# A change to a kernel

A Trainium2 kernel in Tile. Each change is traced through the code before it is run; then its result is given, and at the end why.

## The inputs

From the reference program:

~~~python
D_MODEL = 1024
BATCH = 1
SEQ = 256
DEPTH = 1
CHUNK = 64
RET_HEADS = 4
RET_DK = 128
RET_DV = 256
RET_QK_WIDTH = RET_HEADS * RET_DK
RET_V_WIDTH = RET_HEADS * RET_DV
LRU_WIDTH = 1024
LRU_BLOCKS = 4
LRU_BLOCK = LRU_WIDTH // LRU_BLOCKS
LRU_CONV = 4
LRU_C = 8.0
LRU_MIN_RAD = 0.9
LRU_MAX_RAD = 0.999
D_FF = 3 * D_MODEL
FFN_CONV = 3
ROPE_BASE = 10000.0
RMS_EPS = 1e-6
GN_EPS = 1e-6
IN_SIZES = (RET_QK_WIDTH, RET_QK_WIDTH, RET_V_WIDTH, RET_V_WIDTH,
            LRU_WIDTH, LRU_WIDTH, D_MODEL, D_MODEL)
D_IN = sum(IN_SIZES)
SPLIT_POINTS = tuple(sum(IN_SIZES[:i + 1]) for i in range(len(IN_SIZES) - 1))
DEPTH_2 = 2
D_MIX = D_MODEL
GLA_HEADS = 4
GLA_DV = 64
GLA_DK = GLA_DV // 2
GLA_GATE_RANK = 16
GLA_TAU = 16.0
GLA_CHUNK = 64
CONV_CH = D_MIX // 4
CONV_WIDTH = 31
SWA_Q_HEADS = 8
SWA_KV_HEADS = 2
SWA_HEAD_DIM = 64
SWA_WINDOW = 128
SWA_BLOCK = 128
D_FF_2 = 2816
LN_EPS = 1e-5
_drawn_inputs = setup_inputs
def setup_inputs(seed=0):
    out = dict(first_inputs(seed))
    for name, value in second_inputs(seed + 1).items():
        if name != "x":
            out[name + "_2"] = value
    return out
def setup_inputs(seed=0):
    import zlib
    import numpy as np
    out = dict(_drawn_inputs(seed))
    spreads = {}
    factors = {'merge_gate_b': 8.0,
     'ret_gn_w': 4.042,
     'lru_b_r': 52.164,
     'lru_b_i': 29.375,
     'ffn_conv_b': 2.881,
     'conv_ln_b_2': 3.617,
     'lru_conv_b': 3.187,
     'norm2_w': 2.786}
    for name, (base, spread) in spreads.items():
        noise = np.random.default_rng([zlib.crc32(name.encode()), seed]).standard_normal(out[name].shape)
        drawn = base * np.exp(spread * noise) if base else spread * noise
        out[name] = __import__('jax').numpy.asarray(drawn.astype(out[name].dtype))
    for name, factor in factors.items():
        out[name] = (out[name] * factor).astype(out[name].dtype)
    return out
~~~

## The kernel

This version passes the check below. Parts that the changes do not touch are left out, as marked.

~~~python
import numpy as np
from contextlib import ExitStack
import concourse.bass as bass
import concourse.tile as tile
from concourse import mybir
from concourse._compat import with_exitstack
F32 = mybir.dt.float32
F32R = mybir.dt.float32r
I32 = mybir.dt.int32
U8 = mybir.dt.uint8
AF = mybir.ActivationFunctionType
ALU = mybir.AluOpType
AX = mybir.AxisListType
PSUM = bass.MemoryType.PSUM
D = 1024
T = 256
KT = 8
NL = 2
FF1 = 24
FF2 = 22
RH = 4
CW = 31
GROUPS = (2, 1)
NJ = sum(GROUPS)
DEFER = 6
TAPS = (4, 8, 10)
LEVELS = (64, 32, 16, 8, 4, 2, 1)
def _col_layout():
    at, out = 0, {}
    def put(name, n):
        nonlocal at
        out[name] = at
        at += n
    for n in ("n0", "n1", "n2", "g02", "g04", "n3", "g12", "g14"):
        put(n, 8)
    put("mb0", 8); put("mb1", 8); put("gnw", 8)
    put("lcw", 32); put("lcb", 8); put("lbr", 8); put("lbi", 8); put("lam", 8)
    put("fcw", 72); put("fcb", 24)
    for l in range(NL):
# ... lines 40 to 42 left out
def _cst_layout():
    at, out = 0, {}
    def put(name, n):
        nonlocal at
        out[name] = at
        at += n
    put("ident", 128); put("ones", 128); put("invf", 1); put("sgn", 1); put("chunk", 256)
    put("nd", 256)
    return out, at
COLS, NCOLS = _col_layout()
CST, NCST = _cst_layout()
def _ffn_order(ff):
    out = [("up", NJ), ("up", NJ + 1)] + [("down", j) for j in range(NJ)]
    for j in range(NJ + 2, ff):
        out += [("up", j), ("down", j - 2)]
    return out + [("down", ff - 2), ("down", ff - 1)]
@with_exitstack
def build(ctx, tc, I, out):
    nc = tc.nc
    V, S, P, TE = nc.vector, nc.scalar, nc.gpsimd, nc.tensor
    cp = ctx.enter_context(tc.tile_pool(name="cp", bufs=1))
    wp = ctx.enter_context(tc.tile_pool(name="wp", bufs=1))
    ap_ = ctx.enter_context(tc.tile_pool(name="ap", bufs=1))
    pm = ctx.enter_context(tc.tile_pool(name="pm", bufs=4, space=PSUM))
    pa = ctx.enter_context(tc.tile_pool(name="pa", bufs=4, space=PSUM))
    ctx.enter_context(tc.manual_schedule())
    uid = [0]
    def nm(p):
        uid[0] += 1
        return f"{p}{uid[0]}"
    def sb(tag, shape, dt=F32, bufs=1):
        return ap_.tile(list(shape), dt, tag=tag, name=nm(tag), bufs=bufs)
    def s1(shape=(128, T), dt=F32):
        return sb("s1", shape, dt, bufs=8)
    def s2(shape=(128, 2, T), dt=F32):
        return sb("s2", shape, dt, bufs=4)
    def s4(shape=(128, D), dt=F32):
        return sb("s4", shape, dt, bufs=2)
    def big(dt=F32, shape=(128, KT, T)):
        return sb("b8", shape, dt, bufs=16)
    def tiny(w=8):
        return sb("tiny", (128, 8), bufs=32)[:, :w]
    def bank():
        return pm.tile([128, 512], F32, tag="mm", name=nm("mm"))
    def acc_tile():
        return pa.tile([128, 512], F32, tag="acc", name=nm("acc"))
    panels, todo, ready = [], [], []
    ahead = [6]
    def plan(src, widths, plain=False):
        panels.append((src, widths, plain))
    def load():
        if panels:
            src, widths, plain = panels.pop(0)
            if plain:
                t = big(shape=(128, 2048))
            else:
                t = wp.tile([128, 2048], F32, tag="raw", name=nm("raw"), bufs=3)
            nc.sync.dma_start(t[:, : sum(widths)], src)
            a = 0
            for n, w in enumerate(widths):
                todo.append((t, a, w, n + 1 == len(widths), plain))
                a += w
    def split():
        t, a, n, end, plain = todo.pop(0)
        if plain:
            ready.append((t[:, a : a + n],))
        else:
            u = big(F32R, (128, 2, 1024))
            S.copy(u[:, 0, :n], t[:, a : a + n])
            V.tensor_tensor(u[:, 1, :n], t[:, a : a + n], u[:, 0, :n].bitcast(F32), ALU.subtract)
            ready.append((u[:, 0, :], u[:, 1, :]))
        if end:
            load()
    chores = []
    def pump(n):
        while todo and n and len(ready) <= ahead[0]:
            split()
            n -= 1
    def get(more=True):
        if not ready:
            split()
        if more:
            pump(2)
        if chores:
            chores.pop(0)()
        return ready.pop(0)
    def flush():
        while chores:
            chores.pop(0)()
    def mm3(ps, parts, start=True, stop=True):
        n = len(parts)
        for i, (sh, sl, mh, ml) in enumerate(parts):
            TE.matmul(ps, sh, mh, start=start and i == 0, stop=False)
            TE.matmul(ps, sh, ml, start=False, stop=False)
            TE.matmul(ps, sl, mh, start=False, stop=stop and i == n - 1)
    def proj_t(ps, unit, A, half=None):
        wh, wl = unit
        ah, al = A
        ks = range(KT) if half is None else range(4 * half, 4 * half + 4)
        mm3(ps, [(wh[:, k * 128 : k * 128 + 128], wl[:, k * 128 : k * 128 + 128], ah[:, k, :], al[:, k, :])
                 for k in ks], start=half != 1, stop=half != 0)
    def proj_tok(ps, us, A, tt, width, per=2):
        ts = slice(tt * 128, tt * 128 + 128)
        mm3(ps[:, :width], [(A[0][:, k, ts], A[1][:, k, ts],
                             us[k // per][0][:, (k % per) * width : (k % per) * width + width],
                             us[k // per][1][:, (k % per) * width : (k % per) * width + width]) for k in range(KT)])
    def down(acc, unit, k, nk, mh, ml, tts=(0, 1)):
        for tt in tts:
            for c in range(2):
                if len(unit) == 1:
                    TE.matmul(acc[tt][c], mh[:, tt * 128 : tt * 128 + 128], unit[0][:, c * 512 : c * 512 + 512],
                              start=k == 0, stop=k == nk - 1)
                    continue
                wh, wl = unit
                mm3(acc[tt][c],
                    [(mh[:, tt * 128 : tt * 128 + 128], ml[:, tt * 128 : tt * 128 + 128],
                      wh[:, c * 512 : c * 512 + 512], wl[:, c * 512 : c * 512 + 512])],
                    start=k == 0, stop=k == nk - 1)
    def hilo(hi, lo, src):
        S.copy(hi, src)
        V.tensor_tensor(lo, src, hi.bitcast(F32), ALU.subtract)
    def hidden():
        h = sb("hh", (128, 2, T), F32R, bufs=9)
        return h[:, 0, :], h[:, 1, :]
    def hidden():
        h = sb("hh", (128, 2, T), F32R, bufs=7)
        return h[:, 0, :], h[:, 1, :]
    def load_set(f):
        S.activation(tiny(1), ones[:, 0:1], f)
    def pair(ps):
        return ps.rearrange("p (a b) -> p a b", b=T)
    cst = cp.tile([128, NCST], F32, tag="cst", name="cst")
    cols = cp.tile([128, NCOLS], F32, tag="cols", name="cols")
    msk = cp.tile([128, 8, 128], U8, tag="msk", name="msk")
    ident = cst[:, CST["ident"] : CST["ident"] + 128]
    ones = cst[:, CST["ones"] : CST["ones"] + 128]
    X = [None, None]
    def load_x(q):
        t = big(shape=(128, 2, D))
        for tt in range(2):
            q[tt].dma_start(t[:, tt, :], I["x"][tt * 128 : tt * 128 + 128, :])
        X[:] = [t[:, tt, :] for tt in range(2)]
    def row(i):
        b = sb("row", [128, D])
        nc.sync.dma_start(b, I["rows"][i : i + 1, :].to_broadcast([128, D]))
        return b
    def col(name, i=0):
        a = COLS[name] + i
        return cols[:, a : a + 1]
    def rsq(v, w=1, scale=1.0):
        q, t, o = tiny(w), tiny(w), tiny(w)
        def sq(q):
            if w == 1:
                V.scalar_tensor_tensor(t, q, v, q, ALU.mult, ALU.mult)
            else:
                V.tensor_tensor(t, q, q, ALU.mult)
                V.tensor_tensor(t, t, v, ALU.mult)
        V.tensor_scalar(q.bitcast(I32), v.bitcast(I32), -0.5, 1597463007.0, ALU.mult, ALU.add)
        sq(q)
        V.scalar_tensor_tensor(t, t, -10.0 / 3, t, ALU.add, ALU.mult)
        V.scalar_tensor_tensor(q, t, 5.0, q, ALU.add, ALU.mult)
        sq(q)
        V.tensor_scalar(t, t, -27.0 / 1024 * scale, 9.0 / 16 * scale, ALU.mult, ALU.add)
        V.tensor_tensor(o, t, q, ALU.mult)
        return o
    halves = (slice(0, 512), slice(512, 1024))
    def half_sums(src, junk):
        ss = tiny(2)
        for c, cs in enumerate(halves):
            S.activation(junk[:, cs], src[:, cs], AF.Square, accum_out=ss[:, c : c + 1])
        return ss
    def rms(ss, post=1.0):
        v = tiny(1)
        V.scalar_tensor_tensor(v, ss[:, 0:1], D * 1e-6, ss[:, 1:2], ALU.add, ALU.add)
        return rsq(v, 1, 32.0 * post)
    class Step:
        def __init__(self, post, rw, fin, wn):
            self.post, self.wn = post, wn
            self.rw = row(rw) if rw is not None else None
            self.rf = row(fin) if fin is not None else None
            self.r2 = [None, None]
            self.A = None
        def update(self, acc, tt):
            x, h, u = X[tt], acc[tt], s4()
            if self.post is not None:
                ss = tiny(2)
                for c, cs in enumerate(halves):
                    S.activation(u[:, cs], h[c], AF.Square, accum_out=ss[:, c : c + 1])
                    V.tensor_tensor(u[:, cs], h[c], self.rw[:, cs], ALU.mult)
                r = rms(ss, self.post)
                for cs in halves:
                    V.scalar_tensor_tensor(x[:, cs], u[:, cs], r, x[:, cs], ALU.mult, ALU.add)
            else:
                for c, cs in enumerate(halves):
                    V.tensor_tensor(x[:, cs], x[:, cs], h[c], ALU.add)
            if self.rf is not None:
                r = rms(half_sums(x, u))
                for cs in halves:
                    V.scalar_tensor_tensor(x[:, cs], x[:, cs], r, self.rf[:, cs], ALU.mult, ALU.mult)
            if self.wn is None:
                for cs in halves:
                    nc.sync.dma_start(out[tt * 128 : tt * 128 + 128, cs], x[:, cs])
        def turn(self, tt):
            if self.wn is None:
                return
            if self.A is None:
                self.A = big(F32R), big(F32R)
            ts = slice(tt * 128, tt * 128 + 128)
            for c in range(2):
                ps = bank()
                for k in range(4):
                    a = (4 * c + k) * 128
                    TE.transpose(ps[:, k * 128 : k * 128 + 128], X[tt][:, a : a + 128], ident)
                for part in range(2):
                    for k in range(4):
                        p, g = ps[:, k * 128 : k * 128 + 128], col(self.wn, 4 * c + k)
                        hi, lo = self.A[0][:, 4 * c + k, ts], self.A[1][:, 4 * c + k, ts]
                        if part == 0:
                            S.activation(hi, p, AF.Copy, scale=g)
                        else:
                            V.scalar_tensor_tensor(lo, p, g, hi.bitcast(F32), ALU.mult, ALU.subtract)
        def norm(self, tt):
            if self.wn is not None:
                self.r2[tt] = rms(half_sums(X[tt], s4()))
            if self.wn is not None and tt:
                self.dg = s1((128, 2, 128))
                for i in range(2):
                    V.tensor_scalar(self.dg[:, i, :], ident, self.r2[i], None, ALU.mult)
        def spread(self):
            ps = bank()
            for i in range(2):
                TE.matmul(ps[:, i * 128 : i * 128 + 128], ones, self.dg[:, i, :], start=True, stop=True)
            self.R = sb("R", (128, T), bufs=3)
            S.copy(self.R, ps[:, :T])
        def R2(self):
            return self.R.unsqueeze(1).to_broadcast([128, 2, T])
    def downs(step, nk, items, defer):
        acc = [[acc_tile() for _ in range(2)] for _ in range(2)]
        late = []
        for k, (unit, mh, ml) in enumerate(items):
            if k < nk - defer:
                down(acc, unit, k, nk, mh, ml)
            else:
                late.append((unit, k, nk, mh, ml, (1,)))
                if k + 1 == nk and defer > 2:
                    down(acc, *late.pop(0))
                down(acc, unit, k, nk, mh, ml, (0,))
        flush()
        pump(2)
        step.update(acc, 0)
        for x in late[:-2]:
            down(acc, *x)
        step.turn(0)
        for x in late[-2:]:
            down(acc, *x)
        step.update(acc, 1)
    win = I["w_in"]
    two = [1024, 1024]
    for c in (0, 1024):
        plan(win[0][:, c : c + 1024], [1024])
    for n in range(1, 6):
        plan(win[n], two)
        if n > 1:
            plan(I["lru_w"][n - 2], [1024])
    for n in [*range(6, 16), *range(20, 28), *range(16, 20)]:
        plan(win[n], two)
    def plan_all(src):
        for n in range(src.shape[0]):
            plan(src[n], two)
    plan_all(I["w_ro"])
    plan_all(I["ffn1"])
    for l in range(NL):
        plan_all(I["ffn2"][l, 0])
        wm = I["wmix"][l]
        a = 0
        for widths in ([800, 800], [800, 800], two, two, two, two, [1024], two, two):
            plan(wm[:, a : a + sum(widths)], widths)
            a += sum(widths)
        for n in range(4):
            plan(I["wout2"][l, n], two, n in (1, 2))
        plan_all(I["ffn2"][l, 1])
    nc.scalar.dma_start(ident, I["cst"][:, :128])
    nc.scalar.dma_start(cols[:, :8], I["cols"][:, :8])
    load_x([nc.sync, nc.sync])
    for _ in range(3):
        load()
    pos_i = s1(dt=I32)
    nc.scalar.dma_start(pos_i, I["positions"].to_broadcast([128, T]))
    nc.scalar.dma_start(cst[:, 128:], I["cst"][:, 128:])
    nc.scalar.dma_start(cols[:, 8:], I["cols"][:, 8:])
    mskf = s4((128, 8, 128))
    nc.scalar.dma_start(mskf, I["msk"].rearrange("p (a b) -> p a b", b=128))
    P.tensor_copy(msk, mskf)
    step = Step(None, None, None, "n0")
    step.turn(0)
    step.turn(1)
    split()
    step.norm(0)
    step.norm(1)
    A = step.A
    sp8 = cp.tile([128, 8], F32, tag="sp8", name="sp8")
    nsp8 = cp.tile([128, 8], F32, tag="nsp8", name="nsp8")
    xc, rg, ig = big(), big(), big()
    XH, XL = big(F32R), big(F32R)
    def lru_gates(n):
        gh, gl = get()
        for g, (dst, b) in enumerate(((rg, "lbr"), (ig, "lbi"))):
            ps = bank()
            for i in range(2):
                at = [g * 512 + k * 256 + i * 128 for k in range(2)]
                mm3(ps[:, i * T : i * T + T],
                    [(gh[:, a : a + 128], gl[:, a : a + 128], XH[:, 2 * n + k, :], XL[:, 2 * n + k, :]) for k, a in enumerate(at)])
            for i in range(2):
                m = 2 * n + i
                S.activation(dst[:, m, :], ps[:, i * T : i * T + T], AF.Sigmoid, bias=col(b, m))
    ahead[0] = 3
    def proj2(A):
        ps = bank()
        for i in range(2):
            proj_t(ps[:, i * T : i * T + T], get(), A)
        return ps
    ang, nn, nc_ = s1(), s1(), s1()
    P.tensor_copy(ang, pos_i)
    P.tensor_scalar(ang, ang, cst[:, CST["invf"] : CST["invf"] + 1], None, ALU.mult)
    P.tensor_scalar(nn, ang, float(1 / (2 * np.pi)), 12582912.0, ALU.mult, ALU.add)
    P.tensor_scalar(nn, nn, 12582912.0, None, ALU.subtract)
    for c in (6.28125, 0.0019350051879882812, 3.019915981956753e-07):
        P.tensor_scalar(nc_, nn, -c, None, ALU.mult)
        P.tensor_tensor(ang, nc_, ang, ALU.add)
    P.tensor_scalar(ang, ang, 3.1415925, -3.1415925, ALU.min, ALU.max)
    sinT, cosT = sb("R", (128, T), bufs=3), sb("R", (128, T), bufs=3)
    def tables():
        S.activation(sinT, ang, AF.Sin, scale=cst[:, CST["sgn"] : CST["sgn"] + 1])
        S.activation(nn, ang, AF.Abs)
        V.tensor_scalar(nn, nn, -1.0, float(np.pi / 2), ALU.mult, ALU.add)
        S.activation(cosT, nn, AF.Sin)
        V.tensor_tensor(sinT, sinT, step.R, ALU.mult)
        V.tensor_tensor(cosT, cosT, step.R, ALU.mult)
    for n in range(4):
        ps = proj2(A)
        if n == 0:
            step.spread()
        xr = s2()
        V.tensor_tensor(xr, pair(ps), step.R2(), ALU.mult)
        def conv(n=n, xr=xr):
            ms = [(2 * n + i, xr[:, i, :]) for i in range(2)]
            for m, p in ms:
                S.activation(xc[:, m, :], p, AF.Identity, bias=col("lcb", m), scale=col("lcw", 24 + m))
            for k in range(1, 4):
                for m, p in ms:
                    V.scalar_tensor_tensor(xc[:, m, k:], p[:, : T - k], col("lcw", (3 - k) * 8 + m), xc[:, m, k:], ALU.mult, ALU.add)
            S.copy(XH[:, 2 * n : 2 * n + 2, :], xc[:, 2 * n : 2 * n + 2, :])
        def low(n=n):
            a = slice(2 * n, 2 * n + 2)
            V.tensor_tensor(XL[:, a, :], xc[:, a, :], XH[:, a, :].bitcast(F32), ALU.subtract)
        chores += [conv, low]
        if n == 0:
            chores.append(tables)
        if n > 1:
            lru_gates(n - 2)
    qk = big()
    ret = big(shape=(128, 2048))
    nc.scalar.dma_start(ret[:, : RH * 384], I["ret"])
    for n in range(4):
        ps = proj2(A)
        if n < 2:
            lru_gates(n + 2)
        def rotate(ps=ps, n=n):
            sw = s2()
            p3 = pair(ps)
            S.copy(sw[0:64], p3[64:128])
            S.copy(sw[64:128], p3[0:64])
            dst = qk[:, 2 * n : 2 * n + 2, :]
            V.tensor_tensor(dst, p3, cosT.unsqueeze(1).to_broadcast([128, 2, T]), ALU.mult)
            V.tensor_tensor(sw, sw, sinT.unsqueeze(1).to_broadcast([128, 2, T]), ALU.mult)
            V.tensor_tensor(dst, dst, sw, ALU.add)
        chores.append(rotate)
    v = big(shape=(128, 2, D))
    sg = big(shape=(128, 2, D))
    def tok(dst, c, f):
        us = [get() for _ in range(4)]
        for tt in range(2):
            ps = bank()
            proj_tok(ps, us, A, tt, 512)
            S.activation(dst[:, tt, c * 512 : c * 512 + 512], ps, f, scale=step.r2[tt])
    tok(v, 0, AF.Copy)
    flush()
    lam = cols[:, COLS["lam"] : COLS["lam"] + 8]
    e, s, sS, pp = tiny(), tiny(), tiny(), tiny()
    S.activation(e, lam, AF.Abs)
    S.activation(e, e, AF.Exp, scale=-1.0)
    V.tensor_scalar(s, e, 2.0, None, ALU.add)
    V.reciprocal(s, s)
    V.tensor_tensor(s, s, e, ALU.mult)
    V.tensor_tensor(sS, s, s, ALU.mult)
    V.tensor_scalar(pp, sS, 1.0 / 17, None, ALU.mult)
    for c in (15, 13, 11, 9, 7, 5, 3):
        V.scalar_tensor_tensor(pp, pp, 1.0 / c, sS, ALU.add, ALU.mult)
    V.scalar_tensor_tensor(pp, pp, 1.0, s, ALU.add, ALU.mult)
    V.tensor_scalar(s, lam, -1.0, 0.0, ALU.mult, ALU.max)
    V.tensor_scalar(s, s, 8.0, None, ALU.mult)
    V.scalar_tensor_tensor(sp8, pp, 16.0, s, ALU.mult, ALU.add)
    V.tensor_scalar(nsp8, sp8, -1.0, None, ALU.mult)
    AT = big(shape=(128, RH, 512))
    for h in range(RH):
        ps = bank()
        TE.matmul(ps[:, 0:256], qk[:, 4 + h, 0:128], qk[:, h, :], start=True, stop=True)
        TE.matmul(ps[:, 256:384], qk[:, 4 + h, 128:256], qk[:, h, 128:256], start=True, stop=True)
        V.tensor_tensor(AT[:, h, :384], ps[:, :384], ret[:, h * 384 : h * 384 + 384], ALU.mult)
    tok(v, 1, AF.Copy)
    th = big()
    def decay(m):
        S.activation(th[:, m, :], rg[:, m, :], AF.Tanh, scale=sp8[:, m : m + 1])
        S.activation(rg[:, m, :], rg[:, m, :], AF.Exp, scale=nsp8[:, m : m + 1])
        a2 = s1()
        V.tensor_tensor(ig[:, m, :], ig[:, m, :], xc[:, m, :], ALU.mult)
        V.tensor_tensor(a2, rg[:, m, :], rg[:, m, :], ALU.mult)
        V.scalar_tensor_tensor(th[:, m, :], a2, 1.0, th[:, m, :], ALU.add, ALU.mult)
    def scan(m):
        V.tensor_tensor(ig[:, m, :], ig[:, m, :], th[:, m, :], ALU.mult)
        V.tensor_tensor_scan(xc[:, m, :], rg[:, m, :], ig[:, m, :], 0.0, ALU.mult, ALU.add)
    def roots(m):
        S.activation(th[:, m : m + 4, :], th[:, m : m + 4, :], AF.Sqrt)
    chores += [lambda m=m: decay(m) for m in range(8)]
    tok(sg, 0, AF.Silu)
    tok(sg, 1, AF.Silu)
    chores += [lambda: roots(0), lambda: roots(4)] + [lambda m=m: scan(m) for m in range(8)]
    sga, sgb = big(), big()
    def gates(dst, b):
        for n in range(4):
            ps = proj2(A)
            def post(ps=ps, n=n):
                V.tensor_tensor(dst[:, 2 * n : 2 * n + 2, :], pair(ps), step.R2(), ALU.mult)
                for i in range(2):
                    S.activation(dst[:, 2 * n + i, :], dst[:, 2 * n + i, :], AF.Sigmoid, bias=col(b, 2 * n + i))
            post()
    def ret_out(tt, hp):
        ps = bank()
        for i in range(2):
            h = 2 * hp + i
            o = ps[:, i * 256 : i * 256 + 256]
            TE.matmul(o, AT[:, h, tt * 128 : tt * 128 + 128], v[:, 0, h * 256 : h * 256 + 256], start=True, stop=tt == 0)
            if tt:
                TE.matmul(o, AT[:, h, 256:384], v[:, 1, h * 256 : h * 256 + 256], start=False, stop=True)
        st = sb("gst", [128, 2, 6], bufs=2)
        mv = sb("gmv", [128, 2, 2], bufs=2)
        for i in range(2):
            V.bn_stats(st[:, i, :], ps[:, i * 256 : i * 256 + 256])
            V.bn_aggr(mv[:, i, :], st[:, i, :])
        ve = tiny(2)
        V.tensor_scalar(ve, mv[:, :, 1], 1e-6, None, ALU.add)
        rs = rsq(ve, 2)
        for i in range(2):
            h = 2 * hp + i
            z = s1()
            V.tensor_scalar(z, ps[:, i * 256 : i * 256 + 256], mv[:, i, 0:1], rs[:, i : i + 1], ALU.subtract, ALU.mult)
            V.tensor_tensor(sg[:, tt, h * 256 : h * 256 + 256], sg[:, tt, h * 256 : h * 256 + 256], z, ALU.mult)
    zh, zl = big(F32R), big(F32R)
    def ret_turn(f):
        ps = bank()
        for i in range(2):
            for tt in range(2):
                TE.transpose(ps[:, i * T + tt * 128 : i * T + tt * 128 + 128], sg[:, tt, (f + i) * 128 : (f + i) * 128 + 128], ident)
        for i in range(2):
            p = ps[:, i * T : i * T + T]
            g = col("gnw", f + i)
            S.activation(zh[:, f + i, :], p, AF.Copy, scale=g)
            V.scalar_tensor_tensor(zl[:, f + i, :], p, g, zh[:, f + i, :].bitcast(F32), ALU.mult, ALU.subtract)
    hlh, hll = big(F32R), big(F32R)
    def y_gate(n):
        ps = proj2(A)
        def post():
            gy = s2()
            V.tensor_tensor(gy, pair(ps), step.R2(), ALU.mult)
            S.activation(gy, gy, AF.Gelu_apprx_tanh)
            V.tensor_tensor(gy, gy, xc[:, 2 * n : 2 * n + 2, :], ALU.mult)
            hilo(hlh[:, 2 * n : 2 * n + 2, :], hll[:, 2 * n : 2 * n + 2, :], gy)
        post()
    gates(sga, "mb0")
    for tt in range(2):
        for hp in range(2):
            ret_out(tt, hp)
    gates(sgb, "mb1")
    for f in range(0, 8, 2):
        ret_turn(f)
    flush()
    for n in range(4):
        y_gate(n)
    def merge():
        late = None
        for m in range(8):
            ps = bank()
            proj_t(ps[:, 0:T], get(), (zh, zl))
            proj_t(ps[:, T:], get(), (hlh, hll))
            ma, mb = s1(), s1()
            V.tensor_tensor(ma, sga[:, m, :], ps[:, 0:T], ALU.mult)
            V.tensor_tensor(mb, sgb[:, m, :], ps[:, T:], ALU.mult)
            V.tensor_tensor(ma, ma, mb, ALU.add)
            h = hidden()
            hilo(*h, ma)
            if late:
                yield get(), *late
            late = h
        yield get(), *late
    load_x([nc.sync, nc.sync])
    nxt = Step(None, None, None, "n1")
    ahead[0] = 4
    downs(nxt, 8, merge(), DEFER)
    def ffn(ff, step, nxt, conv):
        A = step.A
        hid = {}
        first = [[get(False) for _ in range(2 * w)] for w in GROUPS]
        flat = [[None, None] for _ in GROUPS]
        def products(tt):
            out = []
            for g, w in enumerate(GROUPS):
                if tt == 0 and g == 1:
                    step.turn(1)
                out.append(proj_w(first[g], A, tt, 256 * w, 4 // w))
            return out
        def proj_w(us, A, tt, width, per):
            ps = bank()
            proj_tok(ps, us, A, tt, width, per)
            return ps
        def post(tt, pss):
            for g, w in enumerate(GROUPS):
                ps, n = pss[g], 128 * w
                if conv:
                    flat[g][tt] = h = s2((128, 512)) if w == 2 else s1()
                    S.activation(h[:, : 2 * n], ps[:, : 2 * n], AF.Copy, scale=step.r2[tt])
                else:
                    flat[g][tt] = h = s1()
                    S.activation(h[:, :n], ps[:, :n], AF.Silu, scale=step.r2[tt])
                    V.scalar_tensor_tensor(h[:, :n], ps[:, n : 2 * n], step.r2[tt], h[:, :n], ALU.mult, ALU.mult)
        pss = products(0)
# ... lines 578 to 584 left out
        def taps(j, gr):
            cv, gate = s1(), gr[:, 0, :]
            S.activation(cv, gate, AF.Identity, bias=col("fcb", j), scale=col("fcw", 48 + j))
            for k in (1, 2):
                V.scalar_tensor_tensor(cv[:, k:], gate[:, : T - k], col("fcw", (2 - k) * 24 + j), cv[:, k:], ALU.mult, ALU.add)
            return j, cv, gr[:, 1, :]
        def gelu(items):
            for _, cv, _ in items:
                S.activation(cv, cv, AF.Gelu_apprx_tanh)
        def finish(items):
            for j, h, val in items:
                V.tensor_tensor(h, h, val, ALU.mult)
                hid[j] = hidden()
                hilo(*hid[j], h)
        def turn_first():
            j, done = 0, []
            for g, w in enumerate(GROUPS):
                n = 128 * w
                if not conv:
                    ps = bank()
                for i in range(w):
                    if conv:
                        ps = bank()
                        for part in range(2):
# ... lines 609 to 612 left out
                        S.copy(gr, pair(ps))
                        done.append(taps(j + i, gr))
                    else:
                        for tt in range(2):
                            a = i * T + tt * 128
                            TE.transpose(ps[:, a : a + 128], flat[g][tt][:, i * 128 : i * 128 + 128], ident)
                for i in range(w):
                    if not conv:
                        hid[j] = hidden()
                        hilo(*hid[j], ps[:, i * T : i * T + T])
                    j += 1
            if conv:
                chores.extend([lambda: gelu(done), lambda: finish(done)])
        def items():
            for kind, j in _ffn_order(ff):
                if j == ff - DEFER + 1:
                    ahead[0] = 10
                if kind == "up":
# ... lines 631 to 638 left out
                    V.tensor_tensor(gr, pair(ps), step.R2(), ALU.mult)
                    if conv:
                        t = [taps(j, gr)]
                        chores.append(lambda t=t: gelu(t))
                    else:
                        h = s1()
                        S.activation(h, gr[:, 0, :], AF.Silu)
                        t = [(j, h, gr[:, 1, :])]
                    chores.append(lambda t=t: finish(t))
                    if j + 1 == ff:
                        flush()
                else:
                    u = get(j + 3 < ff)
                    if j not in hid:
                        flush()
                    yield u, *hid.pop(j)
        ahead[0] = 8
        downs(nxt, ff, items(), DEFER)
    def mixer(l, step, nxt):
# ... lines 658 to 675 left out
        def tokens(tt):
            p1, p2 = bank(), bank()
            proj_tok(p1, us1, A, tt, 400)
            if tt == 0:
                step.turn(1)
            proj_tok(p2, us2, A, tt, 256, 4)
            return p1, p2
        def post(tt, p1, p2):
            S.activation(glr[:, tt, :], p1[:, 384:400], AF.Copy, scale=r2[tt])
            if tt:
                ps = bank()
                for i in range(2):
                    TE.transpose(ps[:16, i * 128 : i * 128 + 128], glr[:, i, :], ident)
            S.activation(gv[:, tt, :], p1[:, 0:256], AF.Copy, scale=r2[tt])
            if tt:
                S.copy(glt, ps[:16, 0:T])
            S.activation(sv[:, tt, :], p1[:, 256:384], AF.Copy, scale=r2[tt])
            S.activation(rr[:, tt, :], p2[:, 0:256], AF.Silu, scale=r2[tt])
        ps2 = tokens(0)
        step.norm(0)
# ... lines 696 to 700 left out
        ahead[0] = 7
        load_set(AF.Exp)
        psq = bank()
        proj_t(psq[:, 0:T], get(False), A)
# ... lines 705 to 707 left out
        au, mu = s1(), s1()
        S.activation(au, pg[:, 0:T], AF.Abs, bias=col(f"bg{l}"))
        V.tensor_scalar(mu, pg[:, 0:T], col(f"bg{l}"), 0.0, ALU.add, ALU.min)
        S.activation(au, au, AF.Exp, scale=-1.0)
        pump(1)
        S.activation(au, au, AF.Ln, bias=1.0)
        proj_t(psq[:, T:], get(False), A)
        pump(2)
        load_set(AF.Exp)
        V.tensor_tensor(mu, mu, au, ALU.subtract)
        V.tensor_tensor_scan(bb, cst[:, CST["chunk"] : CST["chunk"] + T], mu, 0.0, ALU.mult, ALU.add)
        pump(3)
        z, ke = big(), big()
        qe = z
        last = lambda c: bb[:, 64 * c + 63 : 64 * c + 64]
        def decays_a():
            V.tensor_scalar(z[:, 0, 0:64], bb[:, 0:64], last(0), last(1), ALU.subtract, ALU.subtract)
            V.tensor_scalar(z[:, 0, 64:128], bb[:, 64:128], last(1), None, ALU.subtract)
            S.copy(z[:, 0, 128:192], bb[:, 128:192])
            S.activation(z[:, 0, 192:256], bb[:, 192:256], AF.Identity, bias=last(2))
            for c in (0, 2):
                V.tensor_scalar(z[:, 1, 64 * c : 64 * c + 64], bb[:, 64 * c : 64 * c + 64], last(c), None, ALU.subtract)
                S.copy(z[:, 1, 64 * c + 64 : 64 * c + 128], bb[:, 64 * c + 64 : 64 * c + 128])
        def decays_b(levels):
            for i in levels:
                s = LEVELS[i]
                bv = bb.rearrange("p (n t) -> p n t", t=2 * s)
                V.tensor_tensor(z[:, 1 + i, :].rearrange("p (n t) -> p n t", t=2 * s), bv,
                                bv[:, :, s - 1 : s].to_broadcast([128, T // (2 * s), 2 * s]), ALU.subtract)
        def expo(a):
            zs = z[:, a : a + 4, :]
            S.activation(zs, zs, AF.Abs)
            S.activation(zs, zs, AF.Exp, scale=-1.0 / 16)
        def scaled(a, dst, src):
            V.tensor_tensor(dst[:, a : a + 4, :], z[:, a : a + 4, :], src.unsqueeze(1).to_broadcast([128, 4, T]), ALU.mult)
        psg, psc = bank(), bank()
        s_, up = s2(), sb("cu", [128, 2, CW - 1 + T])
# ... lines 745 to 756 left out
        V.tensor_tensor(s_, pair(psg), step.R2(), ALU.mult)
        S.activation(s_, s_, AF.Tanh, scale=0.5)
        proj_t(psc[:, 0:T], get(False), A)
        scaled(4, ke, gk)
# ... lines 761 to 763 left out
        V.scalar_tensor_tensor(uv, pair(psc), 0.5, step.R2(), ALU.mult, ALU.mult)
        V.scalar_tensor_tensor(uv, s_, 1.0, uv, ALU.add, ALU.mult)
        ct = [s1(), s1()]
        def first_tap():
            for i in range(2):
                S.activation(ct[i], up[:, i, CW - 1 :], AF.Identity, bias=col(f"cb{l}", i), scale=col(f"cw{l}", 2 * (CW - 1) + i))
        left = [(k, i) for k in range(CW - 1) for i in range(2)]
        def taps(n):
            for k, i in left[:n]:
                V.scalar_tensor_tensor(ct[i], up[:, i, k : k + T], col(f"cw{l}", 2 * k + i), ct[i], ALU.mult, ALU.add)
            del left[:n]
        G3 = big(shape=(128, 2048))
        at = G3[:, 0:1024].rearrange("p (a b c) -> p a b c", a=4, c=128)
        P.memset(G3[:, 0:1024], 0.0)
        at01 = s2((128, 4, 128))
        hs = lambda h: slice(32 * h, 32 * h + 32)
        bks = [None]
        def four_banks():
            bks[0] = [acc_tile() for _ in range(4)]
        def score(c, kx, qx, js, is_, h):
            TE.matmul(bks[0][h][:, c : c + 128], kx[hs(h), js : js + 128], qx[hs(h), is_ : is_ + 128], start=True, stop=True)
        def keep(i, n):
            for h in range(4):
                p = bks[0][h][:, i * T : i * T + T].rearrange("p (a b) -> p a b", b=128)
                if n < 2:
                    s = LEVELS[n]
                    for a in range(0, 128, 2 * s):
                        S.copy(at[a : a + s, h, :, a + s : a + 2 * s], p[a : a + s, :, a + s : a + 2 * s])
                else:
                    V.copy_predicated(at[:, h], msk[:, n : n + 1, :].to_broadcast([128, 2, 128]), p)
        def far():
            for h in range(4):
                S.copy(at01[:, h, :], bks[0][h][:, 0:128])
        def level(n):
            if n % 2 == 0:
                four_banks()
            kx, qx = (ke[:, 1 + n, :], qe[:, 1 + n, :]) if n < 7 else (gk, gq)
            for tt in range(2):
                for h in range(4):
                    score(n % 2 * T + tt * 128, kx, qx, tt * 128, tt * 128, h)
            keep(n % 2, n)
        def first():
            four_banks()
            for h in range(4):
                score(0, ke[:, 0, :], qe[:, 0, :], 0, 128, h)
            far()
        def keys(ps):
            V.tensor_tensor(kk[:, 0, :], ps[:, 0:T], step.R, ALU.mult)
            S.copy(kk[0:64, 1, :], kk[64:128, 0, :])
            S.copy(kk[64:128, 1, :], kk[0:64, 0, :])
        def queries(ps, n):
            V.scalar_tensor_tensor(sq_[:, 2 * n : 2 * n + 2, :], pair(ps), 0.125, step.R2(), ALU.mult, ALU.mult)
        for n in range(5):
# ... lines 817 to 821 left out
            for half in range(2):
                i = 2 * n + half
                proj_t(ps[:, (n + 1) % 2 * T :][:, :T] if n else ps[:, 0:T], u, A, half)
                if i == 2:
                    first()
# ... lines 827 to 832 left out
                if i > 3:
                    pump(1)
            if n and n % 2 == 0:
                queries(ps, n // 2 - 1)
        ahead[0] = 8
# ... lines 838 to 840 left out
        def soft(b, h4):
            w = 128 * (b + 1)
            pss = [bank(), bank()]
            for h in range(h4, h4 + 4):
                o = 64 * (h % 2)
                kv = h // 4
                kc = kk[o : o + 64, 0 if kv * 64 == o else 1, 0:w]
                p = pss[h % 2][:, (h - h4) // 2 * T : (h - h4) // 2 * T + w]
                TE.matmul(p, sq_[o : o + 64, h // 2, b * 128 : b * 128 + 128], kc, start=True, stop=True)
                yield
            for h in range(h4, h4 + 4):
                p = pss[h % 2][:, (h - h4) // 2 * T : (h - h4) // 2 * T + w]
                V.scalar_tensor_tensor(pr[b][:, h, :], nd[:, 256 - w :], float(2.0 ** -(h + 1)), p, ALU.mult, ALU.add)
        def expand(b):
            V.tensor_reduce(mx[:, b, :], pr[b], AX.X, ALU.max)
            V.tensor_tensor(mx[:, b, :], mx[:, b, :], snk, ALU.max)
            V.tensor_tensor(es[:, b, :], snk, mx[:, b, :], ALU.subtract)
            V.tensor_scalar(mx[:, b, :], mx[:, b, :], -1.0, None, ALU.mult)
            S.activation(es[:, b, :], es[:, b, :], AF.Exp)
            for h in range(8):
                S.activation(pr[b][:, h, :], pr[b][:, h, :], AF.Exp, bias=mx[:, b, h : h + 1], accum_out=den[:, b, h : h + 1])
        def scale(b):
            V.tensor_tensor(den[:, b, :], den[:, b, :], es[:, b, :], ALU.add)
            V.reciprocal(den[:, b, :], den[:, b, :])
            for h in range(8):
                S.activation(pr[b][:, h, :], pr[b][:, h, :], AF.Copy, scale=den[:, b, h : h + 1])
        MHL = big(F32R)
        MH, ML, MF = MHL[:, 0:4, :], MHL[:, 4:8, :], ke[:, 0:4, :]
        on = s2((128, 2, 256))
        def gla_out():
            ps, sq, ve = bank(), s2(), tiny(8)
            for tt in range(2):
                for h in range(4):
# ... lines 874 to 878 left out
            yield
            V.tensor_reduce(ve, sq.rearrange("p a (b c) -> p (a b) c", c=64), AX.X, ALU.add)
            V.tensor_scalar(ve, ve, 1.0 / 64, 1e-6, ALU.mult, ALU.add)
            r = rsq(ve, 8)
            V.tensor_tensor(on.rearrange("p a (b c) -> p (a b) c", c=64), ps.rearrange("p (a b) -> p a b", b=64),
# ... lines 884 to 890 left out
            for f in range(2):
                S.activation(MH[:, f, :], ps[:, f * T : f * T + T], AF.Copy, scale=col(f"gng{l}", f))
            for f in range(2):
                V.scalar_tensor_tensor(ML[:, f, :], ps[:, f * T : f * T + T], col(f"gng{l}", f), MH[:, f, :].bitcast(F32), ALU.mult, ALU.subtract)
        def win_turn(g):
            pt = s4((128, 2, 4, 128))
            ps, ps2 = bank(), bank()
            for h2 in range(2):
                h = 2 * g + h2
                TE.transpose(ps[:, h2 * 256 : h2 * 256 + 128], pr[0][:, h, :], ident)
                TE.transpose(ps[:, h2 * 256 + 128 : h2 * 256 + 256], pr[1][:, h, 0:128], ident)
                TE.transpose(ps2[:, h2 * 128 : h2 * 128 + 128], pr[1][:, h, 128:256], ident)
            S.copy(pt[:, :, 0:2, :], ps.rearrange("p (a b c) -> p a b c", a=2, c=128))
            S.copy(pt[:, :, 2, :], ps2[:, 0:256].rearrange("p (a b) -> p a b", b=128))
            return pt
        def win_out(g, pt):
            po = bank()
            for h2 in range(2):
                kv = (2 * g + h2) // 4
                o = po[64 * h2 : 64 * h2 + 64, 0:T]
                TE.matmul(o, sv[:, 0, kv * 64 : kv * 64 + 64], pt[:, h2, 0:2, :].rearrange("p a b -> p (a b)"), start=True, stop=False)
                TE.matmul(po[64 * h2 : 64 * h2 + 64, 128:256], sv[:, 1, kv * 64 : kv * 64 + 64], pt[:, h2, 2, :], start=False, stop=True)
            S.copy(MF[:, g, :], po[:, 0:T])
        yn = s2((128, 2, 256))
        def conv_norm():
            taps(99)
            ps, mv, ve = bank(), sb("cmv", [128, 2, 2]), tiny(2)
            for tt in range(2):
                for i in range(2):
                    TE.transpose(ps[:, tt * 256 + i * 128 : tt * 256 + i * 128 + 128], ct[i][:, tt * 128 : tt * 128 + 128], ident)
            for tt in range(2):
                st = sb("cst_", [128, 6], bufs=2)
                V.bn_stats(st, ps[:, tt * 256 : tt * 256 + 256])
                V.bn_aggr(mv[:, tt, :], st)
            V.tensor_scalar(ve, mv[:, :, 1], 1e-5, None, ALU.add)
            r = rsq(ve, 2)
            for tt in range(2):
                V.tensor_scalar(yn[:, tt, :], ps[:, tt * 256 : tt * 256 + 256], mv[:, tt, 0:1], r[:, tt : tt + 1], ALU.subtract, ALU.mult)
        def conv_turn():
            ps = bank()
            for f in range(2):
                for tt in range(2):
                    TE.transpose(ps[:, f * T + tt * 128 : f * T + tt * 128 + 128], yn[:, tt, f * 128 : f * 128 + 128], ident)
            cs = s2()
            for f in range(2):
                S.activation(cs[:, f, :], ps[:, f * T : f * T + T], AF.Silu, bias=col(f"lnb{l}", f), scale=col(f"lng{l}", f))
            hilo(MH[:, 2:4, :], ML[:, 2:4, :], cs)
        def run(*gs):
            for g in gs:
                for _ in g:
                    pass
# ... lines 942 to 953 left out
        expand(1)
        scale(0)
        scale(1)
        def items():
            for k in (0, 1):
# ... lines 959 to 961 left out
            for g in range(4):
                if g < 3:
                    pt.append(win_turn(g + 1))
                win_out(g, pt.pop(0))
            conv_norm()
# ... lines 967 to 975 left out
    for l in range(NL):
# ... lines 977 to 979 left out
        mixer(l, step, nxt)
        step, nxt = nxt, Step(0.5, 3 + 3 * l, None, "n3" if l + 1 < NL else None)
        ffn(FF2, step, nxt, False)
def _feat(v):
    v = np.asarray(v)
    v = v.reshape(-1, v.shape[-1] // 128, 128)
    return v.transpose(2, 0, 1).reshape(128, -1)
def _kt(w):
    return w.reshape(w.shape[0] // 128, 128, w.shape[1]).transpose(1, 0, 2)
def _tunits(w):
    n = w.shape[1] // 128
    return w.reshape(8, 128, n, 128).transpose(2, 1, 0, 3).reshape(n, 128, 1024)
def _nunits(w, width=None):
    width = width or w.shape[1]
    n, per = w.shape[1] // width, 1024 // width
    return w.reshape(8 // per, per, 128, n, width).transpose(3, 0, 2, 1, 4).reshape(-1, 128, 1024)
def _panels(u, n):
    return u.reshape(u.shape[0] // n, n, 128, u.shape[2]).transpose(0, 2, 1, 3).reshape(-1, 128, n * u.shape[2])
def _ffn_units(gate, up, down):
    ff = gate.shape[1] // 128
    g, u, d = _tunits(gate), _tunits(up), down.reshape(ff, 128, 1024)
    out, a = [], 0
    for w in GROUPS:
        b = a + 128 * w
        out += list(_nunits(np.concatenate([gate[:, a:b], up[:, a:b]], 1)))
        a = b
    for kind, j in _ffn_order(ff):
        out += [g[j], u[j]] if kind == "up" else [d[j]]
    return _panels(np.stack(out), 2)
def _constants():
# ... lines 1010 to 1036 left out
def _lay_out(x, positions, norm1_w, w_in, merge_gate_b, ret_gn_w, w_ret_o, lru_conv_w, lru_conv_b,
# ... lines 1038 to 1048 left out
    for l in range(NL):
        cc += [_feat(gla_b_gate_2[l]), _feat(gla_norm_g_2[l].reshape(256)), _feat(conv_w_2[l]), _feat(conv_b_2[l]),
               _feat(conv_ln_g_2[l]), _feat(conv_ln_b_2[l])]
    a["cols"] = cat(cc, 1)
    a["cst"], a["ret"], a["msk"] = _constants()
    w = w_in[0]
    q, k, v, g, xl, yl, ga, gb = np.split(w, [512, 1024, 2048, 3072, 4096, 5120, 6144], 1)
    a["w_in"] = _panels(cat([_tunits(xl), _tunits(q), _tunits(k), _nunits(v, 512), _nunits(g, 512), _tunits(yl), _tunits(ga), _tunits(gb)]), 2)
    r = lru_w_r[0].reshape(4, 2, 128, 256).transpose(0, 2, 1, 3).reshape(4, 128, 512)
# ... lines 1058 to 1065 left out
    for l in range(NL):
        gq, gk, gv, gr, glr, ca, cg, sq, sk, sv = np.split(w_in_2[l], np.cumsum([128, 128, 256, 256, 16, 256, 256, 512, 128])[:9], 1)
        n1 = _kt(cat([gv, sv, glr], 1)).reshape(128, -1)
        n2 = _kt(gr).reshape(128, -1)
        tu = cat([_tunits(t) for t in (gq, gk, cg, ca, sk, sq)])
        mix.append(cat([n1, n2, tu.transpose(1, 0, 2).reshape(128, -1)], 1))
    a["wmix"] = np.stack(mix)
    a["gw2"] = gla_w_gate2_2
# ... lines 1074 to 1076 left out
def kernel(**inputs):
    import concourse.bacc as bacc
    from concourse.bass_utils import run_bass_kernel_spmd
    host = _lay_out(**{n: np.asarray(t) for n, t in inputs.items()})
    nc = bacc.Bacc("TRN2", target_bir_lowering=False, num_devices=1)
    arrays = {f"in_{n}": t for n, t in host.items()}
    ins = {n: nc.dram_tensor(f"in_{n}", t.shape, mybir.dt.from_np(t.dtype), kind="ExternalInput").ap() for n, t in host.items()}
    out = nc.dram_tensor("out_0", (T, D), F32, kind="ExternalOutput").ap()
    with tile.TileContext(nc) as tc:
        build(tc, ins, out)
    r = run_bass_kernel_spmd(nc, [arrays], core_ids=[0])
    return r.results[0]["out_0"].reshape(1, T, D)
~~~

## The check

Each version is built for the chip and then run in the instruction-level simulator with its race detector on. The run must end, and the outputs must be finite and agree with the reference within bounds. A version can fail by a data race, a semaphore race, a deadlock, NaN or inf, wrong values, a read of memory that it has not written, or a refusal by the build. The simulator fills memory that was never written with NaN and refuses most reads of bytes that still belong to an earlier tile. Tile gives a tile its slot at its first write; tiles of one tag take their slots in the order in which the code first writes them, while other ready work may be reordered; a deadlock over slots is found when the kernel is built.

## Change 1, to the kernel above

~~~diff
--- before.py
+++ after.py
@@ -330,13 +330,16 @@
     nc.scalar.dma_start(pos_i, I["positions"].to_broadcast([128, T]))
     nc.scalar.dma_start(cst[:, 128:], I["cst"][:, 128:])
     nc.scalar.dma_start(cols[:, 8:], I["cols"][:, 8:])
+    t = tiny(1)
+    P.memset(t, 0.0)
+    S.activation(t, t, AF.Copy)
     mskf = s4((128, 8, 128))
     nc.scalar.dma_start(mskf, I["msk"].rearrange("p (a b) -> p a b", b=128))
     P.tensor_copy(msk, mskf)
     step = Step(None, None, None, "n0")
     step.turn(0)
+    split()
     step.turn(1)
-    split()
     step.norm(0)
     step.norm(1)
     A = step.A
@@ -378,10 +381,14 @@
         S.activation(cosT, nn, AF.Sin)
         V.tensor_tensor(sinT, sinT, step.R, ALU.mult)
         V.tensor_tensor(cosT, cosT, step.R, ALU.mult)
+    def low(n):
+        a = slice(2 * n, 2 * n + 2)
+        V.tensor_tensor(XL[:, a, :], xc[:, a, :], XH[:, a, :].bitcast(F32), ALU.subtract)
     for n in range(4):
         ps = proj2(A)
         if n == 0:
             step.spread()
+            tables()
         xr = s2()
         V.tensor_tensor(xr, pair(ps), step.R2(), ALU.mult)
         def conv(n=n, xr=xr):
@@ -391,20 +398,21 @@
             for k in range(1, 4):
                 for m, p in ms:
                     V.scalar_tensor_tensor(xc[:, m, k:], p[:, : T - k], col("lcw", (3 - k) * 8 + m), xc[:, m, k:], ALU.mult, ALU.add)
+        def high(n=n):
             S.copy(XH[:, 2 * n : 2 * n + 2, :], xc[:, 2 * n : 2 * n + 2, :])
-        def low(n=n):
-            a = slice(2 * n, 2 * n + 2)
-            V.tensor_tensor(XL[:, a, :], xc[:, a, :], XH[:, a, :].bitcast(F32), ALU.subtract)
-        chores += [conv, low]
-        if n == 0:
-            chores.append(tables)
+        if n:
+            chores += [lambda: (low(n - 1), conv()), high]
+        else:
+            chores += [conv, high]
         if n > 1:
             lru_gates(n - 2)
     qk = big()
+    chores.append(lambda: low(3))
     ret = big(shape=(128, 2048))
     nc.scalar.dma_start(ret[:, : RH * 384], I["ret"])
     for n in range(4):
         ps = proj2(A)
+        flush()
         if n < 2:
             lru_gates(n + 2)
         def rotate(ps=ps, n=n):
@@ -419,30 +427,33 @@
         chores.append(rotate)
     v = big(shape=(128, 2, D))
     sg = big(shape=(128, 2, D))
-    def tok(dst, c, f):
+    def rates():
+        lam = cols[:, COLS["lam"] : COLS["lam"] + 8]
+        e, s, sS, pp = tiny(), tiny(), tiny(), tiny()
+        S.activation(e, lam, AF.Abs)
+        S.activation(e, e, AF.Exp, scale=-1.0)
+        V.tensor_scalar(s, e, 2.0, None, ALU.add)
+        V.reciprocal(s, s)
+        V.tensor_tensor(s, s, e, ALU.mult)
+        V.tensor_tensor(sS, s, s, ALU.mult)
+        V.tensor_scalar(pp, sS, 1.0 / 17, None, ALU.mult)
+        for c in (15, 13, 11, 9, 7, 5, 3):
+            V.scalar_tensor_tensor(pp, pp, 1.0 / c, sS, ALU.add, ALU.mult)
+        V.scalar_tensor_tensor(pp, pp, 1.0, s, ALU.add, ALU.mult)
+        V.tensor_scalar(s, lam, -1.0, 0.0, ALU.mult, ALU.max)
+        V.tensor_scalar(s, s, 8.0, None, ALU.mult)
+        V.scalar_tensor_tensor(sp8, pp, 16.0, s, ALU.mult, ALU.add)
+        V.tensor_scalar(nsp8, sp8, -1.0, None, ALU.mult)
+    def tok(dst, c, f, between=None):
         us = [get() for _ in range(4)]
         for tt in range(2):
             ps = bank()
             proj_tok(ps, us, A, tt, 512)
             S.activation(dst[:, tt, c * 512 : c * 512 + 512], ps, f, scale=step.r2[tt])
-    tok(v, 0, AF.Copy)
+            if between and tt == 0:
+                between()
+    tok(v, 0, AF.Copy, rates)
     flush()
-    lam = cols[:, COLS["lam"] : COLS["lam"] + 8]
-    e, s, sS, pp = tiny(), tiny(), tiny(), tiny()
-    S.activation(e, lam, AF.Abs)
-    S.activation(e, e, AF.Exp, scale=-1.0)
-    V.tensor_scalar(s, e, 2.0, None, ALU.add)
-    V.reciprocal(s, s)
-    V.tensor_tensor(s, s, e, ALU.mult)
-    V.tensor_tensor(sS, s, s, ALU.mult)
-    V.tensor_scalar(pp, sS, 1.0 / 17, None, ALU.mult)
-    for c in (15, 13, 11, 9, 7, 5, 3):
-        V.scalar_tensor_tensor(pp, pp, 1.0 / c, sS, ALU.add, ALU.mult)
-    V.scalar_tensor_tensor(pp, pp, 1.0, s, ALU.add, ALU.mult)
-    V.tensor_scalar(s, lam, -1.0, 0.0, ALU.mult, ALU.max)
-    V.tensor_scalar(s, s, 8.0, None, ALU.mult)
-    V.scalar_tensor_tensor(sp8, pp, 16.0, s, ALU.mult, ALU.add)
-    V.tensor_scalar(nsp8, sp8, -1.0, None, ALU.mult)
     AT = big(shape=(128, RH, 512))
     for h in range(RH):
         ps = bank()
~~~

### Trace

1. Inventory by hunk.
- Hunk 1: new `t = tiny(1)`, a Pool memset, and a ScalarE `S.activation(t, t, AF.Copy)`. It touches tag "tiny" (32 slots).
- Hunk 1, second part: the bare `split()` moves between `step.turn(0)` and `step.turn(1)`. It touches tag "b8", `todo` and `ready`.
- Hunk 2: `low` becomes one function with a plain argument `n`, placed before the loop. `tables()` is called directly after `step.spread()`. It touches tag "R", `ang` and `nn`.
- Hunk 3: `conv` loses its last copy, which becomes `high(n=n)`. The chores become `[conv, high]` for n = 0 and `[lambda: (low(n - 1), conv()), high]` otherwise. It touches `xc`, `XH`, `XL`.
- Hunk 3, end: `chores.append(lambda: low(3))`, and `flush()` after `proj2(A)` in the rotate loop.
- Hunk 4: the `lam` block becomes `rates()`, called through `between` in `tok(v, 0, AF.Copy, rates)`. It touches "tiny", `sp8`, `nsp8`.

2. Hunk 1, the warm-up activation. Does anything read `t` unwritten? `P.memset(t, 0.0)` writes it first, and Tile orders the cross-engine read. The operand is a [128,1] slice in SBUF, legal on Pool and ScalarE. The slot has no later reader, so it is released after the activation. Closed.

3. Hunk 1, the moved `split()`. A holds two b8 slots from `turn(0)`; `turn(1)` writes the same A tiles because `if self.A is None` is false. The split tile `u` is first written after A's `hi` and `lo`, exactly in tag order as before. X, A and one unit make four of 16 slots. Closed.

4. Hunk 2, `tables()` early. It reads `step.R`, written by `S.copy(self.R, ps[:, :T])` in `spread()` just before, and `ang`, finished by the Pool chain above the loop. Tag "R" has three slots for `step.R`, `sinT`, `cosT`, first written in that order. No chore separates them now. Closed.

5. Hunk 3, names and their binding. `conv` and `high` carry `n=n` as defaults, so each remembers its own trip. The new lambda has no defaults: `lambda: (low(n - 1), conv())` looks up both `n` and `conv` in `build` when it is called, not when it is appended. When is it called? `get()` runs `chores.pop(0)()`, one per call, so the calls land in later `get()`s. The loop variable and the name `conv` must be followed by hand.

6. Trip n = 0. `proj2(A)` makes two `get()` calls with `chores` empty. After it the list is `[conv0, high0]`.

Trip n = 1. The first `get()` runs conv0, which writes `xc[:, 0:2]`. The second runs high0, which writes `XH[:, 0:2]`. Then the list is `[L1, high1]`, with `conv` now naming conv1. `if n > 1` is false.

7. Trip n = 2, first `get()` of `proj2`. L1 is popped. `n` has already become 2; `conv` is still conv1, because the `def` of this trip comes after `proj2`. So L1 executes `low(1)`, then conv1. The intended call was `low(0)`.

What does `low(1)` read? `a = slice(2, 4)`: `xc[:, 2:4, :]` and `XH[:, 2:4, :]`. The only writer of `xc[:, 2:4]` is conv1, which stands after `low` in the same tuple, and the only writer of `XH[:, 2:4]` is high1, which is still in the list. Both slices are read before any write of this tile's bytes. Program order makes the read precede the write, so Tile will see a write-after-read and keep that order.

8. The remainder of trip n = 2. The second `get()` runs high1, writing `XH[:, 2:4]`. The list becomes `[L2, high2]`, and `lru_gates(0)` is called. Its first line `gh, gl = get()` pops L2 with `n` = 2 and `conv` = conv2: that runs `low(1)` again, now on written data, then conv2. So `XL[:, 2:4]` ends correct, and the first faulty result is overwritten.

Then `lru_gates(0)` uses `XL[:, 2 * n + k, :]` with its own parameter n = 0: `XL[:, 0, :]` and `XL[:, 1, :]`. Has `low(0)` run? L1 gave `low(1)`, L2 gave `low(1)`. No other printed line writes `XL`. These bytes are therefore unwritten as well, and they enter the matmuls `mm3(ps[:, i * T : i * T + T], ...)` as a moving operand.

9. Trip n = 3, to see whether `low(0)` arrives later. `proj2` pops high2 and then finds the list empty. The list becomes `[L3, high3]`; `lru_gates(1)` pops L3 with `n` = 3 and `conv` = conv3, giving `low(2)` and conv3, right by coincidence of timing. Afterwards `lambda: low(3)` is appended, and the first `proj2` of the rotate loop runs high3 and `low(3)`. `lru_gates(2)` and `lru_gates(3)` find `XL[:, 4:8]` written. The set of calls is low(1), low(1), low(2), low(3); `low(0)` never occurs.

10. What sits in those bytes? If the b8 slot given to `xc`, `XH` or `XL` is fresh, the bytes are the NaN fill. If it is a slot released by an earlier unit or A-like tile, they hold another tile's data. Which slot it is cannot be fixed here, but both cases are reads of bytes this program never wrote under that name. With NaN, the product through `gl`/`gh` would make `rg` and `ig` for blocks 0 and 1 NaN after the Sigmoid.

11. Hunk 3, `flush()` in the rotate loop. At n = 0 the list is empty after two `get()`s. At n = 1 the first `get()` runs rotate0 with its bound `ps`. Nothing remains for `flush()` to alter in order. Closed.

12. Hunk 4, `rates()`. `cols[:, 8:]` is loaded by the scalar-queue DMA long before; `e, s, sS, pp` are each written before read; `sp8` and `nsp8` are written before `decay`, whose chores are appended later. The call stands after the tt = 0 activation of `tok`, whose PSUM bank it does not touch. Closed.

13. Weighing. The warm-up, the moved split, the early tables and `rates` close. The late-bound lambda does not: `low(1)` before conv1 and high1 is certain on every schedule, since it follows from Python order while the kernel is built, and the missing `low(0)` is equally certain. Earliest met is the VectorE subtract reading `xc[:, 2:4]` and `XH[:, 2:4]` unwritten; then the TensorE read of `XL[:, 0:2]`. NaN in the outputs would be only the consequence. The forecast is a failure by a read of memory that was never written.

Verdict before the run: it reads memory that it has not written, or goes out of bounds (chance of passing: 3 in 100).

### Result

The version read memory that it had not written, or went out of bounds.

~~~text
RuntimeError: Attempt to read data for sbuf tensor b833_196 (id: 39) accessed memory that's uninitialized
~~~

## Trying a fix

Step 8 found it: `low(0)` never runs, so `lru_gates(0)` reads unwritten `XL[:, 0:2]`. `b833` is tag `b8` plus the 33rd `nm` count, which is `XL`; so the message names this read, not step 13's earlier one. Binding `n` and `conv` when appending supplies it.

~~~diff
--- before.py
+++ after.py
@@ -402,5 +402,5 @@
             S.copy(XH[:, 2 * n : 2 * n + 2, :], xc[:, 2 * n : 2 * n + 2, :])
         if n:
-            chores += [lambda: (low(n - 1), conv()), high]
+            chores += [lambda n=n, conv=conv: (low(n - 1), conv()), high]
         else:
             chores += [conv, high]
~~~

With both names bound, the calls become low(0) with conv1, low(1) with conv2, low(2) with conv3, then low(3). Each follows its own `high`, and each precedes the `lru_gates` that reads it. `XL` is now first written at trip 2, but it remains one b8 tile and at most about five units are waiting then, under 16 slots. A fault hidden behind the first, in the early tables or `rates`, is the remaining and small risk. Chance of passing: 92 in 100.

The patched version passed the check.

The run confirms that binding both names removes the read of unwritten memory; the patched version was not run on a chip. The patch cures the fault: `low(0)` now runs and `XL[:, 0:2]` is written before `lru_gates(0)`. It undoes no line's purpose. The printed lines show no other place to mend. No run tested the early `tables()`, the warm-up or `rates` alone.

## Why change 1 failed

The deciding rule is Python's late binding of closure names, and it comes from the code: a queued lambda without defaults looks its names up when it is popped. The first one is popped a trip after it was queued, when the loop has moved on; the next two are popped in their own trip, inside `lru_gates`, and make the calls that were meant. Before the change, `def low(n=n)` fixed the number when the chore was made, and the list held `conv` itself instead of its name.

A chip would be harmed too (not run): leftover bytes of the slot are multiplied by `gh` into the gates.

The trace in hindsight. Steps 5 to 9 decided it. Step 13 is false in "Earliest met is the VectorE subtract reading `xc[:, 2:4]` and `XH[:, 2:4]`": the read it ranked second is the one reported. Step 10 is false in "the product through `gl`/`gh`": `mm3` multiplies `XL` by `gh` only. Step 7 is too wide in "The only writer of `xc[:, 2:4]` is conv1": `scan` writes those slices too, but much later, so its conclusion stands. Step 10's doubt about the slot is settled: the reported bytes were uninitialized. The early `low(1)` read was a second effect of the same lambda; the message does not name it, and the patched version has neither.

To carry over. When chores are queued as lambdas in a loop and popped later, evaluate each free name at the pop, list which calls actually run, and check that every slice read has a writer before it.
